# A change to a kernel

A Trainium2 kernel in raw Bass. Each change is traced through the code before it is run; then its result is given, and at the end why.

## The inputs

From the reference program:

~~~python
D_MODEL = 1024
BATCH = 1
SEQ = 256
DEPTH = 4
N_MIXERS = 3
N_A_LAYERS = (DEPTH + 2) // 3
N_B_LAYERS = (DEPTH + 1) // 3
N_C_LAYERS = DEPTH // 3
RMS_EPS = 1e-6
CONV_W = 3
NA_HEAD_DIM = 64
NA_HEADS = D_MODEL // NA_HEAD_DIM
GRID_W = 64
NA_MAX_ROWS = 8
NA_COLS = 16
NA_QCOLS = 16
NA_SPAN = NA_QCOLS + NA_COLS
HYENA_ORDER = 2
HYENA_BANDS = 16
HYENA_EMB = 1 + 2 * HYENA_BANDS
HYENA_FILTER_HIDDEN = 64
HYENA_DECAY_TARGET = 1e-2
HYENA_FAST_DECAY = 0.3
HYENA_SLOW_DECAY = 1.5
FFN_HIDDEN = ((8 * D_MODEL + 3 * 256 - 1) // (3 * 256)) * 256
DEPTH_2 = 1
N_META = 16
CHUNK = 128
META_PAD = (-N_META) % CHUNK
RET_HEADS = 8
RET_DK = 64
RET_DV = 128
RET_QK_W = RET_HEADS * RET_DK
RET_V_W = RET_HEADS * RET_DV
MLA_HEADS = 8
MLA_Q_RANK = 384
MLA_KV_RANK = 256
MLA_NOPE = 64
MLA_ROPE = 32
MLA_DV = 64
MLA_QK = MLA_NOPE + MLA_ROPE
D_FF = ((-(-8 * D_MODEL // 3) + 255) // 256) * 256
ROPE_BASE = 10000.0
GN_EPS = 1e-5
D_IN = int(sum(SPLIT_SIZES))
def setup_inputs(seed=0):
    out = dict(first_inputs(seed))
    for name, value in second_inputs(seed + 1).items():
        if name != "x":
            out[name + "_2"] = value
    return out
def setup_inputs(seed=0):
    import zlib
    import numpy as np
    out = dict(_drawn_inputs(seed))
    spreads = {}
    factors = {'b_q_norm_g': 8.0,
     'b_k_norm_g': 8.0,
     'b_rpb': 8.0,
     'c_short_b': 7.004,
     'c_f_b1': 8.0,
     'c_f_b2': 8.0,
     'c_f_freq': 8.0,
     'norm_mix_w_2': 8.0,
     'ret_gn_w_2': 8.0,
     'mla_q_norm_w_2': 8.0,
     'mla_kv_norm_w_2': 8.0,
     'norm_ffn_w_2': 7.53}
    for name, (base, spread) in spreads.items():
        noise = np.random.default_rng([zlib.crc32(name.encode()), seed]).standard_normal(out[name].shape)
        drawn = base * np.exp(spread * noise) if base else spread * noise
        out[name] = __import__('jax').numpy.asarray(drawn.astype(out[name].dtype))
    for name, factor in factors.items():
        out[name] = (out[name] * factor).astype(out[name].dtype)
    return out
~~~

## The kernel

This version passes the check below. Parts that the changes do not touch are left out, as marked.

~~~python
import math
from contextlib import ExitStack
import numpy as np
import concourse.bass as bass
from concourse import mybir
F32 = mybir.dt.float32
F32R = mybir.dt.float32r
ALU = mybir.AluOpType
ACT = mybir.ActivationFunctionType
AXX = mybir.AxisListType.X
P = 128
D = 1024
C = D // P
SEQ, META = 256, 16
L = SEQ + META
FF = 2816
FC = FF // P
DEPTH = 4
K8, K11 = 8, FC // 2
# ... lines 20 to 24 left out
NH, HD, GW = 16, 64, 64
RH, RDK, RDV = 8, 64, 128
MH, NOPE, ROPE, MDV = 8, 64, 32, 64
MQK = NOPE + ROPE
# ... lines 29 to 31 left out
EMB, FHID, NFFT = 33, 64, 2 * SEQ
# ... lines 33 to 41 left out
    return at
NVEC = _vec_layout()
# ... lines 44 to 50 stand in the diff
NCON = _con_layout()
WINDOW = (0, 32, 96, 128)
# ... lines 53 to 77 left out
RTAB = {"center": 0, "rot": P, "cos": 2 * P, "sin": 2 * P + L, "back": 2 * P + 2 * L,
        "ahead": 2 * P + 2 * L + 3 * SEQ}
NRTAB = 2 * P + 2 * L + 6 * SEQ
MTAB = {"rot": 0, "cos": P, "sin": P + L}
NMTAB = P + 2 * L
HC = 512
HJ = HC // P
# ... lines 85 to 92 left out
class Chain:
    def __init__(self, eng, sem):
        self.eng, self.sem, self.n = eng, sem, 0
    def __call__(self, ins):
        self.n = self.n + 1
        ins.then_inc(self.sem, 1)
        self.eng.wait_ge(self.sem, self.n)
def build(nc, a, out):
    ctx = ExitStack()
    def sem(name):
        return ctx.enter_context(nc.semaphore(name))
    def sb(name, shape, dt=F32):
        return ctx.enter_context(nc.sbuf_tensor(name, shape, dt))
    def overlay(scope, parts):
        got = {}
        with ExitStack() as stage:
            for name, shape, dt in parts:
                got[name] = stage.enter_context(nc.sbuf_tensor(f"{scope}_{name}", shape, dt))
        return got
# ... lines 112 to 115 left out
    hyx = overlay("hyx", [("ab", [P, 2, 2, HC], F32), ("ut", [P, 2, HC], F32), ("am", [P, 2, HC], F32)])
# ... lines 117 to 120 left out
    con = sb("con", [P, NCON])
    eps = sb("eps", [P, 2])
    sumsq = sb("sumsq", [P, L])
    square = sb("square", [P, 2, L])
    root = sb("root", [P, L])
    rinv = sb("rinv", [P, L])
    mean_sq = sb("mean_sq", [P, L])
    newton = sb("newton", [P, L])
    gate = sb("gate", [P, 2, L])
# ... lines 130 to 139 stand in the diff
    cm = overlay("conv", Y + [("c", [P, C, SEQ], F32), ("cv", [P, C, SEQ], F32), ("cu", [P, 2, SEQ + 2], F32)])
    at = overlay("att", Y + [("qkv", [P, 24, SEQ], F32), ("sq", [P, 4, SEQ], F32), ("km", [NH, SEQ], F32),
                             ("kt", [NH, SEQ], F32), ("kr", [NH, SEQ], F32), ("qm", [P, 2 * NH], F32),
                             ("qt", [P, 2 * NH], F32), ("qr", [P, 2 * NH], F32), ("gain", [P, 1], F32),
                             ("bias", [P, 8, 4, P], F32), ("tab", [P, NATAB], F32), ("s", [P, 3, 4, P], F32),
                             ("pt", [P, 2, 4, P], F32), ("vt", [P, 8, 4, P], F32), ("mx", [P, 3, 4], F32),
# ... lines 146 to 153 stand in the diff
                             ("dec", [P, 2, RH], F32), ("lg", [P, 2, RH], F32)])
    ML0 = [("retyh", [P, C, L], F32R), ("retyl", [P, C, L], F32R), ("yh", [P, 4, L], F32R), ("yl", [P, 4, L], F32R)]
# ... lines 156 to 163 left out
                                          ("g", [P, 16, SEQ], F32)]) | mlx
    def filter_parts(n):
# ... lines 166 to 175 stand in the diff
        return vec[:, bass.ds(VEC[name] + m, 1)]
    def k_(name, n, rows=P):
        return con[0:rows, CON[name]:CON[name] + n]
    ident, ones = k_("ident", P), k_("ones", P)
# ... lines 180 to 186 left out
    loaded = [sem(f"panel_loaded{i}") for i in range(RING)]
    start_loaded = sem("start_loaded")
    filt_loaded = sem("filt_loaded")
    panel_hi, panel_lo, panel_used = sem("panel_hi"), sem("panel_lo"), sem("panel_used")
    bank_free = sem("proj_bank_free")
    x_hi, x_lo = sem("x_hi"), sem("x_lo")
    norm_total, root_ready, rinv_ready = sem("norm_total"), sem("root_ready"), sem("rinv_ready")
    squared, sum_added = sem("squared"), sem("sum_added")
    gate_silu, hid_ready, hid_hi, hid_lo = sem("gate_silu"), sem("hid_ready"), sem("hid_hi"), sem("hid_lo")
    y_ready, y_hi, y_lo = sem("y_ready"), sem("y_hi"), sem("y_lo")
    dve_chain, act_chain, pool_chain = sem("dve_chain"), sem("act_chain"), sem("pool_chain")
    eps_set = sem("eps_set")
    filt_ps, filt_arg, filt_sin = sem("filt_ps"), sem("filt_arg"), sem("filt_sin")
# ... lines 200 to 207 stand in the diff
                                       "qps", "qraw", "rot", "q", "kps", "k", "scores", "max", "exp", "p",
                                       "turned", "pt0", "pt", "out")}
    gate_on = sem("gate_on")
    first_squares = sem("first_squares")
    conv_in, first_tap = sem("conv_in"), sem("first_tap")
    out_ready, stored = sem("out_ready"), sem("stored")
# ... lines 214 to 226 left out
    def _(sp):
        sp.dma_start(x[:, :, A], a["xT"]).then_inc(start_loaded, 16)
        sp.dma_start(x[:, :, 0:META], a["metaT"]).then_inc(start_loaded, 16)
        sp.dma_start(vec[:], a["vec"]).then_inc(start_loaded, 16)
        sp.dma_start(con[:], a["con"]).then_inc(start_loaded, 16)
        sp.dma_start(filt_in[:], a["filt_in"]).then_inc(filt_loaded, 16)
        sp.dma_start(filt_w2[:], a["filt_w2"]).then_inc(filt_loaded, 16)
        def panels(ph, first, n):
            src, width = (a["w8"], K8 * P) if ph.k == K8 else (a["w11"], K11 * P)
            def one(i, j):
                p = ph.p0 + first + j + 4 * i
                slot = (ph.p0 + first + j) % RING
                if ph.p0 + first >= RING:
                    sp.wait_ge(panel_lo, p - RING + 1)
                sp.dma_start(raw[:, slot, 0:width], src[ph.block0 + first + j + 4 * i]).then_inc(loaded[slot], 16)
            if n >= 8:
                with sp.Fori(0, n // 4) as i:
                    for j in range(4):
                        one(i, j)
                for j in range(n % 4):
                    one(n // 4, j)
            else:
# ... lines 249 to 257 stand in the diff
            ph = PH[name]
            if name == "in0":
                panels(ph, 0, 4)
                panels(ph, 4, 20)
            elif name == "up0":
                panels(ph, 0, 8)
                sp.dma_start(at["tab"][:], a["att_tab"]).then_inc(na["loaded"], 16)
                for q in range(4):
                    panels(ph, 8 + 4 * q, 4)
                    sp.dma_start(at["bias"][:, 2 * q:2 * q + 2], a["bias"][:, 2 * q:2 * q + 2]).then_inc(bias_loaded, 16)
                panels(ph, 24, ph.n - 24)
            elif name == "in2":
                panels(ph, 0, 8)
# ... lines 271 to 282 stand in the diff
                panels(ph, 0, 8)
                sp.wait_ge(panel_used, ph.p0)
                sp.dma_start(rt["tab"][:], a["ret_tab"]).then_inc(re["loaded"], 16)
                sp.dma_start(rt["dec"][:], a["decays"].broadcast_to([P, 2, RH])).then_inc(re["loaded"], 16)
# ... lines 287 to 289 left out
            elif name == "in_gate":
                panels(ph, 0, 4)
                sp.wait_ge(re["centred"], RH)
                sp.wait_ge(re["sd"], RH)
                sp.dma_start(ml["tab"][:], a["mla_tab"]).then_inc(ms["loaded"], 16)
                sp.dma_start(ml["uq"][:], a["uq"]).then_inc(ms["loaded"], 16)
                sp.dma_start(ml["uk"][:], a["uk"]).then_inc(ms["loaded"], 16)
                sp.dma_start(ml["uv"][:], a["uv"]).then_inc(ms["loaded"], 16)
# ... lines 298 to 300 left out
        for m in range(C):
            sp.wait_ge(out_ready, m + 1)
            sp.dma_start(out[:, m, :], x[:, m, A]).then_inc(stored, 16)
        sp.wait_ge(stored, 16 * C)
    @block.tensor
    def _(pe):
        def panel(ph, i, j, hi, lo, cols, ready, place=None):
# ... lines 308 to 316 left out
            for tile, ks in groups:
# ... lines 318 to 324 left out
                for k in ks:
# ... lines 326 to 329 left out
                    last = k == (FC - 1 if ph.k == K11 else len(ks) - 1)
# ... lines 331 to 361 left out
        def product(name, hi, lo, cols, ready, norm=None):
# ... lines 363 to 377 left out
            for j in range(ph.n % 4):
                panel(ph, rounds, j, hi, lo, cols, None)
# ... lines 380 to 390 stand in the diff
                return at["tab"][0:rows, ATAB[name] + at0:ATAB[name] + at0 + n]
            def head_sums(m):
# ... lines 393 to 418 left out
            def scores(u):
# ... lines 420 to 424 left out
                rows = slice(HD * (u % 2), HD * (u % 2) + HD)
# ... lines 426 to 432 left out
            def turn_weights(u):
# ... lines 434 to 440 left out
                mm.then_inc(na["turned"], 1)
            def weigh_values(u):
# ... lines 443 to 447 left out
                rows = slice(HD * (u % 2), HD * (u % 2) + HD)
# ... lines 449 to 464 left out
            for t in range(12):
# ... lines 466 to 475 left out
                    turn_weights(t - 3)
                if 4 <= t:
# ... lines 478 to 513 stand in the diff
                panel(ph, 0, j, xh, xl, A, None)
# ... lines 515 to 558 stand in the diff
                    mm.then_inc(hs["back"], 1)
            pe.wait_ge(y_lo, YBASE["in2"] + C)
# ... lines 561 to 571 left out
        def retention():
# ... lines 573 to 589 left out
            for t in range(RH + 6):
                h = t
                if h < RH:
                    rows = slice(RDK * (h % 2), RDK * (h % 2) + RDK)
# ... lines 594 to 623 left out
        def latent():
# ... lines 625 to 654 left out
            for t in range(MH + 4):
# ... lines 656 to 673 left out
                if 0 <= h < MH:
# ... lines 675 to 678 left out
                    rows = slice(MDV * (h % 2), MDV * (h % 2) + MDV)
# ... lines 680 to 709 left out
        norm = 0
# ... lines 711 to 739 left out
    def steps(eng, ph, first, n, step, chain=None, per=0, ahead=4, loop=True):
# ... lines 741 to 763 left out
    def _(act):
        link = Chain(act, act_chain)
# ... lines 766 to 776 left out
        def only_split(ph, first=0, n=None):
# ... lines 778 to 780 left out
        def residual_split(ph, gain, norm, cols):
            half = ph.k == K11
# ... lines 783 to 823 left out
        def y_high(ph, first, n, dst, cols, ready0):
            w = slice(0, cols.stop - cols.start)
            def step(i, j, k):
                split_hi(ph, first, i, j, k)
                act.wait_ge(y_ready, ready0 + j + 1 + 4 * i)
                nc.scalar.copy(dst[:, j + 4 * i, cols], hid[:, j % 2, w]).then_inc(y_hi, 1)
            steps(act, ph, first, n, step)
        def attention():
            ph = PH["in1"]
            def square(m):
# ... lines 834 to 845 left out
            for t in range(11):
# ... lines 847 to 853 left out
                if 0 <= c < 8:
                    act.wait_ge(na["vps"], c + 1)
                    nc.scalar.copy(at["vt"][:, c].rearrange("p a b -> p (a b)"), bank[7][:]).then_inc(na["vt"], 1)
                u = t - 1
                if 0 <= u < 8:
# ... lines 859 to 863 left out
                    e.then_inc(na["exp"], 1)
                u = t - 3
                if 0 <= u < 8:
                    act.wait_ge(na["turned"], u + 1)
                    if u >= 2:
                        act.wait_ge(na["out"], u - 1)
# ... lines 870 to 901 stand in the diff
            if h >= 2:
                act.wait_ge(re["sd"], h - 1)
            nc.scalar.activation(rt["e1"][:, h % 2].rearrange("p a b -> p (a b)"), back, ACT.Exp,
# ... lines 905 to 915 left out
        def retention():
# ... lines 917 to 930 left out
            def inverse_deviation(half):
                act.wait_ge(re["var"], RH // 2 * (half + 1))
# ... lines 933 to 935 left out
            for t in range(RH + 6):
                h = t - 2
                if 0 <= h < RH:
# ... lines 939 to 941 left out
                    nc.scalar.copy(silu[:, h % 2, Q], bank[3 + h % 2][:, Q]).then_inc(re["y"], 1)
# ... lines 943 to 962 left out
        def latent():
# ... lines 964 to 990 left out
            def turned(h, r):
                tn = JT[r][1]
                act.wait_ge(ms["turned"], 3 * h + r + 1)
                nc.scalar.copy(ml["pt"][0:tn, h % 2, r, :],
                               bank[6 + r % 2][0:tn, Q]).then_inc(ms[("pt0", "pt1", "pt")[r]], 1)
# ... lines 996 to 1039 left out
        norm = 0
        for layer, kind in enumerate(KINDS):
# ... lines 1042 to 1060 left out
            last = layer == DEPTH - 1
# ... lines 1062 to 1086 left out
        link = Chain(pool, pool_chain)
# ... lines 1088 to 1104 left out
    def dve_steps(*args):
        steps(nc.vector, *args, ahead=3)
    @block.vector
    def _(dve):
        link = Chain(dve, dve_chain)
        V = nc.vector
# ... lines 1111 to 1132 left out
        def residual(ph, gain, cols, norm, next_cols):
            w = slice(0, cols.stop - cols.start)
            V.memset(sumsq[:], 0.0).then_inc(sum_added, 1)
            def step(i, j, k):
                half = ph.k == K11
# ... lines 1138 to 1152 left out
        def scaled(ph, first, n, dst, keep=None):
# ... lines 1154 to 1191 left out
        def short_conv(layer):
# ... lines 1193 to 1197 left out
            def conv_step(i, j, k):
                m = j + 4 * i
                cu, cv = cm["cu"][:, j % 2], cm["cv"][:, m, :]
                w = VEC["a_conv"] + ai * 3 * C
                dve.wait_ge(panel_used, ph.p0 + 8 + j + 1 + 4 * i)
                V.tensor_tensor(up[:, j % 2, 0:SEQ], bank[(ph.b0 + j) % 4][:, 0:SEQ], rinv[:, A],
                                ALU.mult).then_inc(bank_free, 1)
                dve.wait_ge(bank_free, ph.t0 + 8 + j + 5 + 4 * i)
                V.tensor_tensor(cu[:, 1:SEQ + 1], up[:, j % 2, 0:SEQ], cm["c"][:, m, :], ALU.mult).then_inc(conv_in, 1)
                split_lo(ph, 8, i, j, k)
                dve.wait_ge(first_tap, TAPS[ph.name] + j + 1 + 4 * i)
                for t in (1, 2):
                    link(V.scalar_tensor_tensor(out=cv, in0=cu[:, t:t + SEQ], scalar=vec[:, bass.ds(w + t * C + m, 1)],
                                                in1=cv, op0=ALU.mult, op1=ALU.add))
# ... lines 1212 to 1226 left out
        def y_from_bank(bufs, c, ps, cols, y0, order=lambda ap: ap):
# ... lines 1228 to 1309 left out
        def hyena():
            ph = PH["in2"]
            link(V.memset(hy["rawz"][:], 0.0))
            def conv_step(i, j, k):
                m = j + 4 * i
                rz, z = hy["rawz"][:, j % 2], hy["z"][:, m, :]
                dve.wait_ge(panel_used, ph.p0 + j + 1 + 4 * i)
                V.tensor_tensor(rz[:, 1:SEQ + 1], bank[(ph.b0 + j) % 4][:, 0:SEQ], rinv[:, A],
                                ALU.mult).then_inc(bank_free, 1)
                split_lo(ph, 0, i, j, k)
                dve.wait_ge(first_tap, TAPS["in2"] + j + 1 + 4 * i)
                for t in (1, 2):
# ... lines 1322 to 1343 stand in the diff
                link(V.tensor_tensor(magnitudes(n), H[:, 0:2, :], H[:, 2:4, :], ALU.max))
                V.tensor_copy(magnitudes(n)[0:1, 0, :], H[0:1, 0, :]).then_inc(hs["am"], 1)
# ... lines 1346 to 1372 stand in the diff
                    V.tensor_tensor(Yv[:, f, :], ur, hc, ALU.mult)
                    link(V.tensor_tensor(hy["t1"][:], us, hsn, ALU.mult))
# ... lines 1375 to 1384 stand in the diff
                    z = hy["z"]
                    link(V.tensor_scalar(t, z[:, cc, :], v("c_skip", order * C + cc), None, ALU.mult))
                    dve.wait_ge(hs["inv"], n + 1)
                    dve.wait_ge(hs["back"], 4 * n + j + 1)
                    link(V.scalar_tensor_tensor(out=t, in0=bank[j][:, 0:SEQ], scalar=hy["inv"][:, n % 2, j:j + 1],
                                                in1=t, op0=ALU.mult, op1=ALU.add))
                    dst = z[:, cc, :] if order == 0 else hid[:, j % 2, 0:SEQ]
                    V.tensor_tensor(dst, z[:, 8 * (order + 1) + cc, :], t, ALU.mult).then_inc(hs["z"], 1)
# ... lines 1393 to 1398 stand in the diff
            dve_steps(ph, 4, 12, scaled(ph, 4, 12, lambda j, m: rt["t"][:, 4 + m, :]))
            dve.wait_ge(re["lg"], 1)
# ... lines 1401 to 1403 left out
            cos, sin = (rt["tab"][:, RTAB[s]:RTAB[s] + L] for s in ("cos", "sin"))
            for i in range(8):
# ... lines 1406 to 1411 left out
                V.tensor_tensor(t, t, up[:, 0, 0:n], ALU.add).then_inc(re["roped"], 1)
# ... lines 1413 to 1442 left out
        def latent():
# ... lines 1444 to 1461 left out
            cos, sin = (ml["tab"][0:MQK, MTAB[s]:MTAB[s] + L] for s in ("cos", "sin"))
# ... lines 1463 to 1468 left out
            for t in range(MH + 5):
# ... lines 1470 to 1474 left out
                if 0 <= h < MH:
                    dve.wait_ge(ms["exp"], h + 1)
# ... lines 1477 to 1482 left out
                if h < MH:
# ... lines 1484 to 1490 left out
                    V.tensor_tensor(q, q, up[0:MQK, 0, Q], ALU.add).then_inc(ms["q"], 1)
# ... lines 1492 to 1501 left out
        V.memset(gate[:, 0, 0:2], 0.0).then_inc(bank_free, 4)
        dve.wait_ge(start_loaded, 64)
        for m in range(C):
            V.tensor_scalar(xh[:, m, A], x[:, m, A], v("mix_g", m), None, ALU.mult).then_inc(x_hi, 1)
            x_low(m, v("mix_g", m), A, 0)
            if m in (3, 5, 7):
                p = m // 2 - 1
                dve.wait_ge(panel_hi, p + 1)
                V.tensor_tensor(wlo[:, p, 0:K8 * P], raw[:, p, 0:K8 * P], whi[:, p, 0:K8 * P].bitcast(F32),
# ... lines 1511 to 1517 stand in the diff
            link(V.tensor_scalar(turns, arg, 1 / (2 * math.pi), ROUND, ALU.mult, ALU.add))
            link(V.tensor_scalar(turns, turns, -ROUND, None, ALU.add))
# ... lines 1520 to 1523 left out
        norm = 0
        for layer, kind in enumerate(KINDS):
# ... lines 1526 to 1539 left out
            last = layer == DEPTH - 1
# ... lines 1541 to 1557 left out
        for j in range(4):
            dve.wait_ge(panel_used, ph_mo.p0 + j + 1)
            for u in range(2):
# ... lines 1561 to 1564 left out
                V.tensor_tensor(hid[:, u, Q], up[:, u, Q], mg["r"][:, m, :], ALU.add).then_inc(y_ready, 1)
            split_lo(ph_mo, 0, 0, j, K8)
            for u in range(2):
                m = 2 * j + u
                dve.wait_ge(y_hi, YBASE["mrg"] + m + 1)
                V.tensor_tensor(mg["yl2"][:, m, A], hid[:, u, Q], mg["yh2"][:, m, A].bitcast(F32),
                                ALU.subtract).then_inc(y_lo, 1)
# ... lines 1572 to 1581 left out
def shape_constants():
    f = np.float32
# ... lines 1584 to 1589 stand in the diff
    for m in range(8):
        att[i, ATAB["kind"] + NH * m + 2 * m + i // HD] = 1
# ... lines 1592 to 1599 left out
    def rope(rows, half, first):
        inv = (f(10000.0) ** (-np.arange(half, dtype=f) / f(half))).astype(f)
        ang = (np.arange(L, dtype=f)[:, None] * inv[None]).astype(f)
        cos, sin, rot = np.ones((P, L), f), np.zeros((P, L), f), np.zeros((P, P), f)
# ... lines 1604 to 1611 left out
    ret = np.zeros((P, NRTAB), f)
    ret[:, 0:P] = np.eye(P) - 1.0 / P
    rot, cos, sin = rope(P, RDK // 2, 0)
# ... lines 1615 to 1617 left out
    for r in range(3):
        j, q = r * P + i[:, None], META + np.arange(SEQ)[None]
        ret[:, RTAB["back"] + r * SEQ:RTAB["back"] + (r + 1) * SEQ] = np.maximum(q - j, 0)
        ret[:, RTAB["ahead"] + r * SEQ:RTAB["ahead"] + (r + 1) * SEQ] = np.maximum(j - q, 0)
    mla = np.zeros((P, NMTAB), f)
# ... lines 1623 to 1635 stand in the diff
    idft = np.concatenate([icos, isin], 0).astype(f).reshape(4, P, SEQ).transpose(1, 0, 2)
    tt = np.linspace(0.0, 1.0, SEQ, dtype=f)
    bands = np.linspace(1e-4, 15, 16, dtype=f)
    ang = (f(2.0 * math.pi) * np.arange(SEQ, dtype=f)[:, None] / f(SEQ) * bands).astype(f)
# ... lines 1640 to 1647 stand in the diff
        k = m.shape[0] // P
        if starts is None:
# ... lines 1650 to 1653 left out
    def add(ts):
# ... lines 1655 to 1675 left out
    add(tiles(w["w_ret_out_2"][0]))
    mo = tiles(w["w_mla_out_2"][0])
# ... lines 1678 to 1691 stand in the diff
    near = np.clip(k // GRID_ROWS - (q // GRID_ROWS)[:, :, None] + 15, 0, 30)
    heads = [4 * (u // 2) + u % 2 + 2 * n for u in range(8) for n in range(2)]
    bias = w["b_rpb"][0][heads][:, rows, near].reshape(8, 2, 2, P, P).transpose(3, 0, 1, 2, 4).reshape(P, 8, 4, P)
    chunked = lambda t: t.reshape(-1, P, t.shape[-1]).transpose(1, 0, 2)
# ... lines 1696 to 1703 stand in the diff
    }
def kernel(**inputs):
# ... lines 1706 to 1709 left out
    args = {n: nc.dram_tensor(f"in_{n}", t.shape, mybir.dt.from_np(t.dtype), kind="ExternalInput").ap()
# ... lines 1711 to 1715 left out
~~~

## The check

Each version is built for the chip and then run in the instruction-level simulator with its race detector on. The run must end, and the outputs must be finite and agree with the reference within bounds. A version can fail by a data race, a semaphore race, a deadlock, NaN or inf, wrong values, a read of memory that it has not written, or a refusal by the build. The simulator fills memory that was never written with NaN and refuses most reads of bytes that still belong to an earlier tile.

## Change 1, to the kernel above

~~~diff
--- before.py
+++ after.py
@@ -44,7 +44,7 @@
 CON = {}
 def _con_layout():
     at = 0
-    for name, n in (("ident", P), ("ones", P)):
+    for name, n in (("ident", P), ("ones", P), ("sign", 1)):
         CON[name] = at
         at += n
     return at
@@ -130,10 +130,10 @@
     silu = sb("silu", [P, 2, L])
     up = sb("up", [P, 2, L])
     hid = sb("hid", [P, 2, L])
-    filt_hid = sb("filt_hid", [FHID, SEQ])
+    filt_hid = sb("filt_hid", [P, SEQ])
     bank = [ctx.enter_context(nc.psum_tensor(f"bank{i}", [P, 512], F32)) for i in range(8)]
-    start = overlay("start", [("conv", [P, 40 * 256], F32), ("filt_in", [EMB, SEQ + FHID], F32),
-                              ("filt_w2", [FHID, FHID], F32), ("filt_x", [FHID, SEQ], F32)])
+    start = overlay("start", [("conv", [P, 40 * 256], F32), ("filt_in", [EMB, SEQ + P], F32),
+                              ("filt_w2", [FHID, P], F32), ("filt_x", [P, SEQ], F32)])
     filt_in, filt_w2, filt_x = start["filt_in"], start["filt_w2"], start["filt_x"]
     ffn = overlay("ffn", [("hh", [P, FC, L], F32R), ("hl", [P, FC, L], F32R)])
     Y = [("yh", [P, C, L], F32R), ("yl", [P, C, L], F32R)]
@@ -146,8 +146,8 @@
                              ("sm", [P, 3, 4], F32), ("rs", [P, 3, 4], F32)])
     hy = overlay("hy", Y + [("z", [P, 24, SEQ], F32), ("rawz", [P, 2, SEQ + 2], F32),
                             ("H", [P, 2, 5, HC], F32), ("frY", [P, 4, HC], F32), ("t1", [P, HC], F32),
-                            ("fdft", [P, 2, 2 * SEQ + P], F32), ("idft", [P, 4, SEQ], F32),
-                            ("decay", [P, 2, HC], F32), ("w3", [FHID, 2, HC], F32), ("inv", [P, 2, HJ], F32)]) | hyx
+                            ("fdft", [P, 2, 2 * SEQ], F32), ("hdft", [P, 4 * P + 4], F32), ("idft", [P, 4, SEQ], F32),
+                            ("decay", [P, 2, HC], F32), ("w3", [P, 2, HC], F32), ("inv", [P, 2, HJ], F32)]) | hyx
     rt = overlay("ret", Y + [("t", [P, 24, L], F32), ("yc", [P, RH, SEQ], F32), ("var", [P, RH, SEQ], F32),
                              ("vt", [P, 3, D], F32), ("e1", [P, 2, 3, SEQ], F32), ("e2", [P, 3, SEQ], F32),
                              ("sd", [P, 2, 3, SEQ], F32), ("tab", [P, NRTAB], F32),
@@ -166,10 +166,12 @@
         return [hy["H"][:, 1, 2 * p:2 * p + 2, :] if n == 0 else hy["ab"][:, p] for p in range(2)]
     def magnitudes(n):
         return hy["frY"][:, 0:2, :] if n == 0 else hy["am"][:]
+    def spectrum_bank(n, i):
+        return bank[(0, 1, 2, 0, 2)[i] + (0 if n else 4)]
     def sum_bank(n):
-        return bank[0 if n else 7]
-    def spectrum_bank(n, i):
-        return bank[1 + i % 3 if n else 4 + i % 3]
+        return bank[3 if n else 7]
+    pair = gate[:].rearrange("p a b -> p (a b)")[:, 0:HC]
+    middle = square[:].rearrange("p a b -> p (a b)")[0:1, 0:HC]
     mg = overlay("mrg", ML0 + [("r", [P, C, SEQ], F32)] +
                  [("yh2", [P, C, L], F32R), ("yl2", [P, C, L], F32R)])
     def v(name, m=0):
@@ -200,8 +202,8 @@
     bias_loaded, bias_masked = sem("bias_loaded"), sem("bias_masked")
     na = {s: sem(f"na_{s}") for s in ("loaded", "squared", "sums", "k_root", "k_inv", "spread", "k_ready", "q_root",
                                       "q_ready", "vps", "vt", "scores", "biased", "exp", "p", "turned", "pt", "out")}
-    hs = {s: sem(f"hy_{s}") for s in ("tables", "filter_in", "F", "fr", "ab", "abs", "am", "norm", "inv", "Hps", "H",
-                                      "turned", "ut", "U", "Y", "back", "z")}
+    hs = {s: sem(f"hy_{s}") for s in ("tables", "filter_in", "ws", "F", "ab", "abs", "am", "norm", "inv", "Hps", "even",
+                                      "middle", "wings", "H", "turned", "ut", "U", "Y", "back", "z")}
     re = {s: sem(f"ret_{s}") for s in ("loaded", "lg", "silu", "rot", "roped", "vps", "vt", "e", "d", "scores", "sd",
                                        "yps", "y", "centred", "yc", "squared", "vps2", "var", "rr")}
     ms = {s: sem(f"mla_{s}") for s in ("loaded", "squared", "sums", "rr", "normed", "krot", "kr", "vps", "vt", "pt1",
@@ -249,9 +251,11 @@
                 for j in range(n):
                     one(0, j)
         def filter_inputs(n):
-            half, order = n // 2, n % 2
-            sp.dma_start(hy["w3"][:], a["filt_w3"][:, 2 * order:2 * order + 2,
-                                                  half * HC:(half + 1) * HC]).then_inc(hs["filter_in"], 16)
+            half, order = n % 2, n // 2
+            for r in range(2):
+                sp.dma_start(hy["w3"][FHID * r:FHID * r + FHID, :, :],
+                             a["filt_w3"][:, 2 * order:2 * order + 2, half * HC:(half + 1) * HC])\
+                    .then_inc(hs["filter_in"], 16)
             sp.dma_start(hy["decay"][:], a["decay"][:, :, half * HC:(half + 1) * HC])\
                 .then_inc(hs["filter_in"], 16)
         for name in ORDER:
@@ -271,12 +275,15 @@
                 sp.wait_ge(panel_used, ph.p0)
                 sp.dma_start(hy["fdft"][:], a["fdft"]).then_inc(hs["tables"], 16)
                 sp.dma_start(hy["idft"][:], a["idft"]).then_inc(hs["tables"], 16)
+                sp.dma_start(hy["hdft"][:], a["hdft"]).then_inc(hs["tables"], 16)
                 filter_inputs(0)
                 panels(ph, 8, 16)
             elif name == "out2":
-                panels(ph, 0, 4)
                 for n in range(1, 4):
-                    sp.wait_ge(hs["fr"], n)
+                    if n == 2:
+                        panels(ph, 0, 4)
+                    sp.wait_ge(hs["ab"], 2 * n)
+                    sp.wait_ge(hs["ws"], n)
                     filter_inputs(n)
                 panels(ph, 4, 4)
             elif name == "in_ret":
@@ -380,11 +387,11 @@
         def filter_layer(layer):
             if layer == 0:
                 pe.wait_ge(filt_loaded, 32)
-                w, y = filt_in[:, SEQ:SEQ + FHID], filt_in[:, 0:SEQ]
+                w, y = filt_in[:, SEQ:SEQ + P], filt_in[:, 0:SEQ]
             else:
                 pe.wait_ge(filt_sin, 1)
-                w, y = filt_w2[:], filt_hid[:]
-            pe.matmul(bank[6][0:FHID, 0:SEQ], w, y, start=True, stop=True).then_inc(filt_ps, 1)
+                w, y = filt_w2[:], filt_hid[0:FHID, :]
+            pe.matmul(bank[6][:, 0:SEQ], w, y, start=True, stop=True).then_inc(filt_ps, 1)
         def attention(norm):
             ph = PH["in1"]
             def tab(name, at0, n, rows=P):
@@ -478,36 +485,45 @@
                     weigh_values(t - 4)
         def hyena(norm):
             def filters(n):
-                pe.wait_ge(hs["filter_in"], 32 * (n + 1))
+                pe.wait_ge(hs["ws"], n + 1)
                 if n == 1:
-                    pe.wait_ge(hs["H"], 5)
+                    pe.wait_ge(hs["wings"], 1)
+                    pe.wait_ge(hs["middle"], 1)
                     pe.wait_ge(hs["inv"], 1)
-                elif n:
-                    pe.wait_ge(hs["Y"], n - 1)
-                for d in range(2):
-                    for r in range(2):
-                        mm = pe.matmul(bank[4 + 2 * d + r][:], filt_hid[:, r * P:(r + 1) * P], hy["w3"][:, d, :],
+                for r in range(2):
+                    if n >= 2:
+                        pe.wait_ge(hs["Y"], 2 * (n - 2) + r + 1)
+                    for part in range(2):
+                        rows = slice(FHID * part, FHID * part + FHID)
+                        mm = pe.matmul(bank[4 + 2 * part + r][:], filt_hid[rows, r * P:(r + 1) * P], pair[rows, :],
                                        start=True, stop=True)
-                mm.then_inc(hs["F"], 1)
+                    mm.then_inc(hs["F"], 1)
             def filter_sums(n):
                 pe.wait_ge(hs["am"], n + 1)
-                if n:
-                    pe.wait_ge(hs["inv"], n)
+                if n >= 2:
+                    pe.wait_ge(hs["z"], HJ * (n - 1))
                 for j in range(HJ):
                     for r in range(2):
                         mm = pe.matmul(sum_bank(n)[:, j:j + 1], magnitudes(n)[:, r, j * P:(j + 1) * P], ones[:, 0:1],
                                        start=r == 0, stop=r == 1)
                 mm.then_inc(hs["norm"], 1)
-            def filter_spectra(n, rows):
-                for i in rows:
-                    part, col = ((0, 0), (0, P), (1, SEQ), (1, SEQ + P), (0, 2 * SEQ))[i]
+            def filter_spectra(n):
+                for i, (part, r) in enumerate(((0, 0), (0, 1), (1, 0), (1, 1), (0, 0))):
                     if i >= 3:
-                        pe.wait_ge(hs["H"], 5 * n + i - 2)
-                    for r in range(2):
-                        mm = pe.matmul(spectrum_bank(n, i)[:], hy["fdft"][:, r, col:col + P],
-                                       filter_parts(n)[part][:, r, :],
-                                       start=r == 0, stop=r == 1)
-                    mm.then_inc(hs["Hps"], 1)
+                        pe.wait_ge(hs["even"], 2 * n + i - 2)
+                    rows = slice(0, P if i < 4 else 1)
+                    pe.matmul(spectrum_bank(n, i)[rows, :], hy["hdft"][:, i * P:i * P + rows.stop],
+                              filter_parts(n)[part][:, r, :], start=True, stop=True).then_inc(hs["Hps"], 1)
+            def turn(u):
+                pe.wait_ge(hs["middle"], u + 1)
+                pe.wait_ge(hs["inv"], u + 1)
+                if u >= 2:
+                    pe.wait_ge(hs["z"], HJ * (u - 1))
+                for r in range(2):
+                    for j in range(HJ):
+                        mm = pe.transpose(bank[2 + r][:, j * P:(j + 1) * P],
+                                          hy["z"][:, HJ * (u % 2) + j, r * P:(r + 1) * P], ident)
+                mm.then_inc(hs["turned"], 1)
             ph = PH["in2"]
             first_panels(ph, xh, xl, A, (x_lo, C * norm), norm, A)
             for j in range(2, 4):
@@ -515,44 +531,42 @@
             with pe.Fori(1, 4) as i:
                 for j in range(4):
                     panel(ph, i, j, xh, xl, A, None)
-            pe.wait_ge(hs["tables"], 32)
+            pe.wait_ge(hs["tables"], 48)
             filters(0)
             for j in range(4):
                 panel(ph, 4, j, xh, xl, A, None)
-            for j, rows in enumerate(((), (0, 1, 2), (3, 4), ())):
+            for j in range(4):
                 panel(ph, 5, j, xh, xl, A, None)
                 if j == 1:
                     filter_sums(0)
-                filter_spectra(0, rows)
+                    filter_spectra(0)
             filters(1)
             pe.wait_ge(bank_free, tiles_out(PH["in2"]))
-            for n in range(4):
-                half = n // 2
-                if 0 < n < 3:
-                    filters(n + 1)
-                if n:
-                    pe.wait_ge(hs["z"], 4 * n)
-                for r in range(2):
-                    for j in range(HJ):
-                        mm = pe.transpose(bank[3 * r][:, j * P:(j + 1) * P],
-                                          hy["z"][:, half * HJ + j, r * P:(r + 1) * P], ident)
-                mm.then_inc(hs["turned"], 1)
-                pe.wait_ge(hs["ut"], n + 1)
-                if n < 3:
-                    pe.wait_ge(hs["fr"], n + 2)
+            turn(0)
+            for u in range(4):
+                pe.wait_ge(hs["ut"], u + 1)
+                if u < 3:
+                    pe.wait_ge(hs["ab"], 2 * u + 4)
                 for i, f in enumerate((0, 2, 1, 3)):
                     for r in range(2):
                         mm = pe.matmul(bank[4 + f][:], hy["fdft"][:, r, f * P:(f + 1) * P], hy["ut"][:, r, :],
                                        start=r == 0, stop=r == 1)
                     if i % 2:
                         mm.then_inc(hs["U"], 1)
-                if n < 3:
-                    filter_sums(n + 1)
-                    filter_spectra(n + 1, range(5))
-                    pe.wait_ge(hs["inv"], n + 2)
-                    pe.wait_ge(hs["H"], 5 * n + 10)
-                pe.wait_ge(hs["Y"], n + 1)
+                if u < 3:
+                    filter_sums(u + 1)
+                    filter_spectra(u + 1)
+                if u < 2:
+                    filters(u + 2)
+                if u < 3:
+                    turn(u + 1)
+                pe.wait_ge(hs["Y"], 2 * u + 2)
+                pe.wait_ge(hs["wings"], min(u + 2, 4))
+                if u == 3:
+                    pe.wait_ge(hs["z"], HJ * u)
                 for j in range(HJ):
+                    if j == 2 and u < 3:
+                        pe.wait_ge(hs["ut"], u + 2)
                     for i in range(4):
                         mm = pe.matmul(bank[j][:, 0:SEQ], hy["frY"][:, i, j * P:(j + 1) * P], hy["idft"][:, i, :],
                                        start=i == 0, stop=i == 3)
@@ -870,32 +884,48 @@
                     nc.scalar.copy(at["pt"][:, u % 2].rearrange("p a b -> p (a b)"), bank[6][:]).then_inc(na["pt"], 1)
         def hyena():
             def magnitudes_of(n):
-                act.wait_ge(hs["ab"], n + 1)
+                act.wait_ge(hs["ab"], 2 * n + 2)
                 for part in range(2):
                     ab = nc.scalar.activation(hy["H"][:, n % 2, 2 * part:2 * part + 2, :], filter_parts(n)[part],
                                               ACT.Abs)
                 ab.then_inc(hs["abs"], 1)
-            def filter_spectra(n, rows):
+            def even_parts(n):
                 act.wait_ge(hs["am"], n + 1)
-                for i in rows:
-                    act.wait_ge(hs["Hps"], 5 * n + i + 1)
-                    nc.scalar.copy(hy["H"][:, n % 2, i, :], spectrum_bank(n, i)[:]).then_inc(hs["H"], 1)
+                for part in range(2):
+                    act.wait_ge(hs["Hps"], 5 * n + 2 * part + 1)
+                    nc.scalar.copy(hy["H"][:, n % 2, 2 * part + 1, :],
+                                   spectrum_bank(n, 2 * part)[:]).then_inc(hs["even"], 1)
+                act.wait_ge(hs["Hps"], 5 * n + 5)
+                nc.scalar.copy(middle, spectrum_bank(n, 4)[0:1, :]).then_inc(hs["middle"], 1)
+            def edges(n):
+                H = hy["H"][:, n % 2]
+                act.wait_ge(hs["wings"], n + 1)
+                act.wait_ge(hs["middle"], n + 1)
+                link(nc.scalar.copy(H[:, 4, :], H[:, 0, :]))
+                link(nc.scalar.copy(H[0:1, 4, :], H[0:1, 1, :]))
+                nc.scalar.copy(H[0:1, 1, :], middle).then_inc(hs["H"], 1)
+            def turned(u):
+                act.wait_ge(hs["turned"], u + 1)
+                nc.scalar.copy(hy["ut"][:, 0, :], bank[2][:])
+                nc.scalar.copy(hy["ut"][:, 1, :], bank[3][:]).then_inc(hs["ut"], 1)
             tap = first_taps(PH["in2"], 0, 16)
             for j in range(4):
                 tap(4, j, K8)
                 if j == 1:
                     magnitudes_of(0)
-            for j, rows in enumerate(((), (0, 1, 2), (3, 4), ())):
+            for j in range(4):
                 tap(5, j, K8)
-                if rows:
-                    filter_spectra(0, rows)
-            for n in range(4):
-                act.wait_ge(hs["turned"], n + 1)
-                nc.scalar.copy(hy["ut"][:, 0, :], bank[0][:])
-                nc.scalar.copy(hy["ut"][:, 1, :], bank[3][:]).then_inc(hs["ut"], 1)
-                if n < 3:
-                    magnitudes_of(n + 1)
-                    filter_spectra(n + 1, range(5))
+                if j == 1:
+                    even_parts(0)
+            edges(0)
+            magnitudes_of(1)
+            turned(0)
+            for u in range(3):
+                even_parts(u + 1)
+                turned(u + 1)
+                edges(u + 1)
+                if u < 2:
+                    magnitudes_of(u + 2)
         def decay(h):
             back = rt["tab"][:, RTAB["back"]:RTAB["back"] + 3 * SEQ]
             ahead = rt["tab"][:, RTAB["ahead"]:RTAB["ahead"] + 3 * SEQ]
@@ -1322,22 +1352,18 @@
                     link(V.scalar_tensor_tensor(out=z, in0=rz[:, t:t + SEQ],
                                                 scalar=vec[:, bass.ds(VEC["c_conv"] + t * 24 + m, 1)], in1=z,
                                                 op0=ALU.mult, op1=ALU.add))
-            dve_steps(ph, 0, 16, conv_step, link, 8)
+            dve_steps(ph, 0, 12, conv_step, link, 8)
+            def wing_weights(n):
+                dve.wait_ge(hs["filter_in"], 48 * (n + 1))
+                V.scalar_tensor_tensor(out=pair, in0=hy["w3"][:, 1, :], scalar=con[:, CON["sign"]:CON["sign"] + 1],
+                                       in1=hy["w3"][:, 0, :], op0=ALU.mult, op1=ALU.add).then_inc(hs["ws"], 1)
             def decayed(n):
-                dve.wait_ge(hs["F"], n + 1)
-                for d in range(2):
-                    for r in range(2):
-                        e = V.tensor_tensor(hy["frY"][:, 2 * d + r, :], bank[4 + 2 * d + r][:], hy["decay"][:, r, :],
-                                            ALU.mult)
-                e.then_inc(hs["fr"], 1)
-            def filters(n):
-                fr = hy["frY"]
-                dve.wait_ge(hs["fr"], n + 1)
-                if n:
-                    dve.wait_ge(hs["Hps"], 5 * n)
-                for part, op in enumerate((ALU.add, ALU.subtract)):
-                    e = V.tensor_tensor(filter_parts(n)[part], fr[:, 0:2, :], fr[:, 2:4, :], op)
-                e.then_inc(hs["ab"], 1)
+                for r in range(2):
+                    dve.wait_ge(hs["F"], 2 * n + r + 1)
+                    for part in range(2):
+                        e = V.tensor_tensor(filter_parts(n)[part][:, r, :], bank[4 + 2 * part + r][:],
+                                            hy["decay"][:, r, :], ALU.mult)
+                    e.then_inc(hs["ab"], 1)
             def filter_magnitudes(n):
                 dve.wait_ge(hs["abs"], n + 1)
                 H = hy["H"][:, n % 2]
@@ -1346,27 +1372,38 @@
             def inverse_sum(n):
                 dve.wait_ge(hs["norm"], n + 1)
                 V.reciprocal(hy["inv"][:, n % 2, :], sum_bank(n)[:, 0:HJ]).then_inc(hs["inv"], 1)
+            def wings(n):
+                H = hy["H"][:, n % 2]
+                dve.wait_ge(hs["even"], 2 * n + 1)
+                dve.wait_ge(hs["Hps"], 5 * n + 2)
+                V.tensor_tensor(H[:, 0, :], H[:, 1, :], spectrum_bank(n, 1)[:], ALU.add)
+                V.tensor_tensor(H[:, 1, :], H[:, 1, :], spectrum_bank(n, 1)[:], ALU.subtract)
+                dve.wait_ge(hs["even"], 2 * n + 2)
+                dve.wait_ge(hs["Hps"], 5 * n + 4)
+                V.tensor_tensor(H[:, 2, :], H[:, 3, :], spectrum_bank(n, 3)[:], ALU.add)
+                V.tensor_tensor(H[:, 3, :], spectrum_bank(n, 3)[:], H[:, 3, :],
+                                ALU.subtract).then_inc(hs["wings"], 1)
+            wing_weights(0)
+            for j in range(4):
+                conv_step(3, j, K8)
             decayed(0)
             for j in range(8):
                 conv_step(4 + j // 4, j % 4, K8)
-                if j == 0:
-                    filters(0)
-                elif j == 3:
+                if j == 3:
                     filter_magnitudes(0)
+                elif j == 5:
+                    wing_weights(1)
                 elif j == 6:
                     inverse_sum(0)
+            wings(0)
+            decayed(1)
+            filter_magnitudes(1)
             for n in range(4):
-                half, order = n // 2, n % 2
-                if n < 3:
-                    decayed(n + 1)
-                    filters(n + 1)
-                    filter_magnitudes(n + 1)
+                half, order = n % 2, n // 2
                 H, Yv = hy["H"][:, n % 2], hy["frY"]
-                dve.wait_ge(hs["H"], 5 * n + 5)
+                dve.wait_ge(hs["H"], n + 1)
                 link(V.memset(H[0:1, 2, :], 0.0))
                 for f in range(2):
-                    if f and n < 3:
-                        inverse_sum(n + 1)
                     dve.wait_ge(hs["U"], 2 * n + f + 1)
                     ur, us = bank[4 + f][:], bank[6 + f][:]
                     hc, hsn, hx = H[:, f, :], H[:, 2 + f, :], H[:, 4 if f == 0 else 1, :]
@@ -1375,10 +1412,15 @@
                     link(V.tensor_tensor(Yv[:, f, :], Yv[:, f, :], hy["t1"][:], ALU.subtract))
                     V.tensor_tensor(Yv[:, 2 + f, :], us, hx, ALU.mult)
                     link(V.tensor_tensor(hy["t1"][:], ur, hsn, ALU.mult))
-                    e = V.tensor_tensor(Yv[:, 2 + f, :], Yv[:, 2 + f, :], hy["t1"][:], ALU.add)
-                    if f == 0:
-                        link(e)
-                e.then_inc(hs["Y"], 1)
+                    V.tensor_tensor(Yv[:, 2 + f, :], Yv[:, 2 + f, :], hy["t1"][:], ALU.add).then_inc(hs["Y"], 1)
+                    dve.wait_ge(hs["Y"], 2 * n + f + 1)
+                if n == 0:
+                    wing_weights(2)
+                if n < 3:
+                    inverse_sum(n + 1)
+                    wings(n + 1)
+                if n < 2:
+                    decayed(n + 2)
                 for j in range(HJ):
                     cc = half * HJ + j
                     t = up[:, j % 2, 0:SEQ]
@@ -1393,6 +1435,10 @@
                     dve.wait_ge(hs["z"], 4 * n + j + 1)
                     if order:
                         y_from_bank(hy, cc, dst, A, YBASE["in2"])
+                if n == 0:
+                    wing_weights(3)
+                if n < 2:
+                    filter_magnitudes(n + 2)
         def retention():
             ph = PH["in_ret"]
             dve_steps(ph, 0, 4, scaled(ph, 0, 4, lambda j, m: rt["t"][:, m, A]))
@@ -1511,7 +1557,7 @@
                                 ALU.subtract).then_inc(panel_lo, 1)
         def filter_argument(layer):
             dve.wait_ge(filt_ps, layer + 1)
-            F_, S_ = slice(0, FHID), slice(0, SEQ)
+            F_, S_ = slice(0, P), slice(0, SEQ)
             arg, turns, r = up[F_, 0, S_], up[F_, 1, S_], filt_x[:]
             bias = v(("f_b1", "f_b2")[layer])[F_, :]
             link(V.tensor_scalar(arg, bank[6][F_, S_], bias, v("f_freq")[F_, :], ALU.add, ALU.mult))
@@ -1584,6 +1630,7 @@
     con = np.zeros((P, NCON), f)
     con[:, CON["ident"]:CON["ident"] + P] = np.eye(P)
     con[:, CON["ones"]:CON["ones"] + P] = 1
+    con[:, CON["sign"]] = np.where(np.arange(P) < FHID, 1, -1)
     i = np.arange(P)
     i = np.arange(P)
     att = np.zeros((P, NATAB), f)
@@ -1623,13 +1670,20 @@
     rot, cos, sin = rope(MQK, ROPE // 2, NOPE)
     mla[:, 0:P], mla[:, P:P + L], mla[:, P + L:] = rot, cos, sin
     t = np.arange(SEQ, dtype=np.float64)
-    w = 2 * np.pi * np.outer(t, t) / NFFT
+    order = np.concatenate([np.arange(P), [P], SEQ - np.arange(1, P)])
+    steps = np.concatenate([np.arange(0, SEQ, 2), np.arange(1, SEQ, 2)])
+    w = 2 * np.pi * np.outer(t, order) / NFFT
     alt = np.where(np.arange(SEQ) % 2, -1.0, 1.0)
     fcos, fsin = np.cos(w), np.sin(w)
+    we, wo = w[0::2, 0:P], w[1::2, 0:P]
+    odd = np.sin(wo)
+    odd[:, 0] = np.sin(np.pi / 2 * t[1::2])
+    hdft = np.zeros((P, 4 * P + 4), f)
+    hdft[:, 0:4 * P] = np.concatenate([np.cos(we), np.cos(wo), np.sin(we), odd], 1)
+    hdft[:, 4 * P] = np.cos(np.pi / 2 * t[0::2])
     fsin[:, 0] = alt
-    last = fcos[:, 0:P].copy()
-    last[:, 0] = alt
-    fdft = np.concatenate([fcos, fsin, last], 1).astype(f).reshape(2, P, -1).transpose(1, 0, 2)
+    fdft = np.concatenate([fcos, fsin], 1).astype(f).reshape(2, P, -1).transpose(1, 0, 2)
+    w = w.T
     icos, isin = 2 * np.cos(w) / NFFT, 2 * np.sin(w) / NFFT
     icos[0] = 1 / NFFT
     isin[0] = alt / NFFT
@@ -1640,8 +1694,8 @@
     z = np.concatenate([tt[:, None], np.cos(ang), -np.sin(ang)], -1).astype(f)
     lt = math.log(1e-2)
     deltas = np.abs(np.linspace(lt / 1.5, lt / 0.3, D, dtype=f))
-    decay = np.exp(-tt[:, None] * deltas).astype(f).reshape(2, P, D).transpose(1, 0, 2)
-    return con, att, ret, mla, fdft, idft, z.T, decay
+    decay = np.exp(-tt[:, None] * deltas).astype(f)[steps].reshape(2, P, D).transpose(1, 0, 2)
+    return con, att, ret, mla, fdft, hdft, idft, z[steps].T, decay
 def lay_out(w):
     cols = lambda t: t.reshape(-1, P).T
     def tiles(m, starts=None):
@@ -1678,14 +1732,14 @@
     add([np.concatenate([mo[2 * i], mo[2 * i + 1]], 1) for i in range(4)])
     add(tiles(w["w_o_2"][0]))
     add_ffn(w["w_ffn_gate_2"][0], w["w_ffn_up_2"][0], w["w_ffn_down_2"][0])
-    pad = lambda t: np.concatenate([t, np.zeros(P - t.shape[0], t.dtype)])[:, None]
+    twice = lambda t: np.concatenate([t, t], -1)
     vec = np.concatenate([
         cols(w["norm_mix_g"]), cols(w["norm_ffn_g"]), cols(w["a_conv_w"]), cols(w["c_short_w"]),
         cols(w["c_short_b"]), cols(w["c_f_skip"]), cols(w["norm_mix_w_2"]), cols(w["norm_ffn_w_2"]),
         cols(w["norm_final_w_2"]), cols(w["ret_gn_w_2"]), cols(w["mla_q_norm_w_2"]), cols(w["mla_kv_norm_w_2"]),
         np.tile(w["b_q_norm_g"][0], 2)[:, None], np.tile(w["b_k_norm_g"][0], 2)[:, None],
-        pad(w["c_f_b1"][0]), pad(w["c_f_b2"][0]), pad(w["c_f_freq"][0])], 1)
-    con, att_tab, ret_tab, mla_tab, fdft, idft, zT, decay = shape_constants()
+        twice(w["c_f_b1"][0])[:, None], twice(w["c_f_b2"][0])[:, None], twice(w["c_f_freq"][0])[:, None]], 1)
+    con, att_tab, ret_tab, mla_tab, fdft, hdft, idft, zT, decay = shape_constants()
     q = P * np.arange(2)[:, None] + np.arange(P)[None]
     k = np.array(WINDOW)[q // QB][:, :, None] + np.arange(P)
     rows = k % GRID_ROWS - (q % GRID_ROWS)[:, :, None] + 7
@@ -1696,8 +1750,8 @@
     return {
         "xT": chunked(w["x"][0].T), "metaT": chunked(w["meta_tokens_2"].T), "vec": vec, "con": con,
         "w8": np.stack(w8), "w11": np.stack(w11), "bias": bias, "att_tab": att_tab,
-        "filt_in": np.concatenate([zT, w["c_f_w1"][0]], 1), "filt_w2": w["c_f_w2"][0],
-        "filt_w3": w["c_f_w3"][0].reshape(FHID, 4, D), "fdft": fdft, "idft": idft, "decay": decay,
+        "filt_in": np.concatenate([zT, twice(w["c_f_w1"][0])], 1), "filt_w2": twice(w["c_f_w2"][0]),
+        "filt_w3": w["c_f_w3"][0].reshape(FHID, 4, D), "fdft": fdft, "hdft": hdft, "idft": idft, "decay": decay,
         "ret_tab": ret_tab, "mla_tab": mla_tab,
         "decays": np.stack([w["ret_decay_fwd_2"][0], w["ret_decay_bwd_2"][0]])[None],
         "uq": chunked(w["w_uq_2"][0]), "uk": chunked(w["w_uk_2"][0]), "uv": chunked(w["w_uv_2"][0]),
~~~

### Trace

1. Hunks in order.
- `CON` gains `sign`.
- `filt_hid`, `filt_in`, `filt_w2`, `filt_x` widen to P rows or columns. `fdft` shrinks to 2*SEQ columns, `hdft` [P, 516] is new, and `w3` goes to P rows.
- `spectrum_bank` becomes 4,5,6,4,6 for n=0 and 0,1,2,0,2 later. `sum_bank` becomes 7, then 3. `pair` lies in `gate`, `middle` in row 0 of `square`.
- Semaphore `fr` goes; `ws`, `even`, `middle`, `wings` come.
- SP: three DMAs (48) per filter input, three tables (48), and out2's order altered.
- PE: row-tiled `filters`, single-matmul spectra, `turn`, new waits.
- ACT: `even_parts`, `edges`, `turned`.
- DVE: `wing_weights`, `decayed` in one pass, `wings`, new loop order.
- Host: even/odd time order, folded frequency order, doubled weights.

2. Do shapes and space hold? `zT` [33,256] plus `twice(w1)` [33,128] gives [33,384], as `filt_in` is declared. Doubled biases give 128 rows. `hy` loses 1024 bytes of `fdft` and gains 2064 of `hdft`. Summed, `hy` is about 93.2 KB, while `ret` (17408+26112+16384+12288+15360+9344 and small parts) is about 97 KB, so `hy` does not set the overlay's top. `start` grows by about 0.5 KB from about 43 KB. `pair` takes 512 of `gate`'s 544 elements and `middle` 512 of `square`'s.

3. Is the filter arithmetic right? `pair` = w3[1]*sign + w3[0]: rows 0..63 give the sum, rows 64..127 the difference. `filt_hid` holds the same hidden values in both halves. `z[steps]` and `decay[steps]` put even times at r=0, odd at r=1, so t=0 is still row 0 of r=0, which the `[0:1, 0, :]` magnitude repair uses. The sine activation that writes `filt_hid` is left out.

4. Is the fold right? At frequency 256-k, cos gains (-1)^t, so H[1]=E-O; sin gains -(-1)^t, so H[3]=O-E. `wings` does both. Row 0 of the second wing stands for 128. Its cosine is `middle` (column 4P, even times only, odd ones vanish). Its sine is `odd[:, 0]`, the even column being sin 0 = 0. E-O at k=0 is frequency 256, which `edges` moves to `H[0:1, 4]` before writing `middle` to `H[0:1, 1]`. `H[0:1, 2]` is cleared. `fsin[:, 0] = alt`, `isin[0]` and the transposed `w` use the same order. The values agree.

5. DMA counting. n=0 has no wait on `ab` or `ws`. n=1 waits `ab`>=2 and `ws`>=1, n=2 waits 4 and 2, n=3 waits 6 and 3. `ws` n follows DVE's wait for 48n, so a later batch cannot fill an earlier wait. `decay` reads end with `ab`=2n, `w3` reads with `ws`=n. Both overwrites are ordered.

6. Can `pair` be overwritten while PE reads it? `wing_weights(1)` follows `decayed(0)`, which waited F>=2. `wing_weights(2)` follows `decayed(1)` (F>=4), and `wing_weights(3)` follows `decayed(2)` (F>=6). PE waits `ws`>=n+1. The two row tiles of one r write banks 4 and 6, or 5 and 7, never one shared bank.

7. Start-up deadlock? PE panels 12..15 need frees from conv 8..11, which precede `wing_weights(0)`. `filters(0)` then gets `ws`=1. SP issues `filter_inputs(1)` before out2's first panels, waiting only for `decayed(0)`, before conv 16. `wing_weights(1)` after conv 21 therefore finds 96. `filter_sums(0)` after panel 21 needs `am`=1, posted after conv 19. ACT reaches `even_parts(0)` after tap 21, whose panel PE has issued. The body of `steps` is left out, but nothing printed forms a cycle.

8. Banks for n=0. Spectrum i=3 reuses bank 4 after `even`>=1, i=4 bank 6 after `even`>=2. `filters(1)` waits `wings`>=1 (banks 4, 5), `middle`>=1 (6), `inv`>=1 (7). ACT's `magnitudes_of(1)` overwrites `H[:,1]`, the parts of n=0; ACT already waited Hps>=5. Every reader is covered.

9. First trip, u=0. `turn(0)` writes banks 2, 3 after all `bank_free`; z 0..7 are complete since `inv`=1 follows conv 22. U(0) goes to 4..7 after `ut`>=1 and `ab`>=4. `filter_sums(1)` uses bank 3, `filter_spectra(1)` banks 0,1,2,0,2, with `even`>=3 and 4 before the reuses. `filters(2)` waits Y>=1 for 4, 6 and Y>=2 for 5, 7. `turn(1)` waits `middle`>=2 (bank 2) and `inv`>=2 (bank 3). Back(0) waits Y>=2 and `wings`>=2 for banks 0, 1, and `ut`>=2 before j=2.

10. Does `decayed(2)` overwrite `ab` while spectrum i=4 of n=1 reads it? `wings(1)` waits only Hps>=9, and i=4 posts 10. However, `decayed(2)` waits F>=5, posted by `filters(2)`, issued later on PE. The Trainium skill's TensorE page says matmuls complete in program order, so i=4 has finished. Abs(1) is covered by DVE's `abs`>=2.

11. Middle trip, u=1. `filter_sums(2)` waits z>=4, so back(0)'s banks 0..3 are read. U(1) waits `ab`>=6. `filters(3)` waits Y>=3, 4. `turn(2)` waits z>=4, so it sees the updated z 0..3. `magnitudes_of(2)` overwrites `H[:,0]` after `ab`>=6, which follows DVE's Y(0) products.

12. Last trips. u=2: `ab`>=8, `am`>=4, z>=8, `turn(3)` z>=8 with z 4..7 updated at n=1. u=3: banks 4..7 were released by Y>=6 at the end of u=2. Back(3) waits Y>=8 and z>=12, while `ut`>=4 covers 2 and 3. `frY` is rewritten only after DVE's `back` waits for the previous n. Order 1 yields channels 0..3 then 4..7, as before.

13. Circular waits in steady state? `am`=3 comes at the end of DVE n=0, needing back(0), which needs `ut`=2 and `wings`=2. ACT posts `ut`=2 before `edges(1)`. `am`=4 needs abs(3), after `edges(2)` and `ab`>=8, posted in DVE n=1 before its z loop. The chain moves forward.

14. Same-engine hazards. `wings` reads H[1] and then overwrites it in place: a write after a read with no wait between, which likely holds here. H[3] is likewise overwritten in place, while `edges` uses `link`, `middle` is waited on, and the last product of each f is followed by a wait on Y. Every changed DVE instruction has at most one PSUM tensor input, and its operands start at partition 0.

15. No fault found. The riskiest access is `decayed(2)` over `ab` against spectrum i=4, closed by `dve.wait_ge(hs["F"], 2 * n + r + 1)` behind PE's in-order completion. The remaining risk lies in left-out lines (`steps`, the sine write). The forecast is a pass.

Verdict before the run: it passes the check (chance of passing: 86 in 100).

### Result

The version passed the check. It also gave the right result on a Trainium2 chip.

## Why change 1 passed

A near version deadlocked:

~~~text
DeadlockException: Deadlock detected!
simulate(): machine quiescent with 19 timeline(s) still parked — deadlock:
  core 0 I-10824: parked on SemWait { wait: SyncWait { sync_type: semaphore, id: 178, ant_name: Some("ret_e"), wait_mode: sem_ge_imm, wait_value: Some(1), wait_reg: None }, receive_overhead_ns: 35 }
  core 0 I-12533: parked on SemWait { wait: SyncWait { sync_type: semaphore, id: 152, ant_name: Some("hy_filter_in"), wait_mode: sem_ge_imm, wait_value: Some(96), wait_reg: None }, receive_overhead_ns: 7 }
[cut]
~~~

From that version to this one:

~~~diff
--- before.py
+++ after.py
@@ -1388,14 +1388,14 @@
                 conv_step(3, j, K8)
             decayed(0)
-            wing_weights(1)
             for j in range(8):
                 conv_step(4 + j // 4, j % 4, K8)
                 if j == 3:
                     filter_magnitudes(0)
+                elif j == 5:
+                    wing_weights(1)
                 elif j == 6:
                     inverse_sum(0)
             wings(0)
             decayed(1)
-            wing_weights(2)
             filter_magnitudes(1)
             for n in range(4):
@@ -1415,4 +1415,6 @@
                     V.tensor_tensor(Yv[:, 2 + f, :], Yv[:, 2 + f, :], hy["t1"][:], ALU.add).then_inc(hs["Y"], 1)
                     dve.wait_ge(hs["Y"], 2 * n + f + 1)
+                if n == 0:
+                    wing_weights(2)
                 if n < 3:
                     inverse_sum(n + 1)
@@ -1420,6 +1422,4 @@
                 if n < 2:
                     decayed(n + 2)
-                    if n == 0:
-                        wing_weights(3)
                 for j in range(HJ):
                     cc = half * HJ + j
@@ -1436,4 +1436,6 @@
                     if order:
                         y_from_bank(hy, cc, dst, A, YBASE["in2"])
+                if n == 0:
+                    wing_weights(3)
                 if n < 2:
                     filter_magnitudes(n + 2)
~~~

The place most easily broken is `wing_weights(1)`, which makes DVE wait for `hy_filter_in` at 48 * 2 = 96. SP issues that batch only under "out2", after all 24 "in2" panels. Each panel waits `sp.wait_ge(panel_lo, p - RING + 1)`. The unprinted `RING` can only be 4: `slot` stays fixed while `p` steps by 4, and the start-up code uses slots 0, 1 and 2. So in2's panel 23 needs panels 0 to 19 split by DVE.

DVE splits three panels ahead (`ahead=3`, and panels 0, 1, 2 split at start-up). After `decayed(0)` it has run conv steps 0 to 15, so panels up to 18 are split, 19 of the 20. The near version called `wing_weights(1)` there: DVE waited for SP's load and SP for DVE's next split. The message shows an instruction parked on `hy_filter_in` at 96. That SP stood at panel 23 is likely, since the parked list is cut.

In this version `elif j == 5:` puts the call after conv step 21. Conv step 16 has already split panel 19, so SP can issue panel 23 and then `filter_inputs(1)`, whose waits on `ab` 2 and `ws` 1 are met. The rule comes from the code: a wait must not stand before the same engine's increment that its producer needs.

The trace in hindsight. Step 7 reached the right outcome on this risk but with a false reason: "waiting only for `decayed(0)`, before conv 16". SP's program order also puts `filter_inputs(1)` behind in2's panel 23, which needs 20 in2 splits, while 19 are done before conv 16. The load can therefore be issued only once conv 16 splits panel 19. Step 15's choice of riskiest access missed this wait. Steps 7 and 15 leaned on the left-out body of `steps`, and step 3 left the sine write open; the simulator run settles both for the simulator, and the separate chip run gave the right result. The later positions of `wing_weights(2)` and `wing_weights(3)` were not run apart from the first move.

To carry over. When an engine gets a wait for a load, walk the loading queue's whole program order before that load, and count whether its ring-slot waits need increments that the waiting engine posts only later.
